# A change to a kernel

A Trainium2 kernel in raw Bass. Each change is traced through the code before it is run; then its result is given, and at the end why.

## The inputs

From the reference program:

~~~python
D_MODEL = 2048
BATCH = 1
SEQ = 256
DEPTH = 1
HEAD_DIM = 128
N_ATTN_HEADS = 8
ATTN_WIDTH = N_ATTN_HEADS * HEAD_DIM
N_CONV_GROUPS = 8
CONV_CH = N_CONV_GROUPS * HEAD_DIM
MIX_WIDTH = ATTN_WIDTH + CONV_CH
IN_COLS = 3 * ATTN_WIDTH + 2 * CONV_CH
CONV_K = 31
MOBA_BLOCK = 256
MOBA_TOPK = 3
Q_CHUNK = 128
D_FF = -(-8 * D_MODEL // (3 * 256)) * 256
N_MOD = 6
RMS_EPS = 1e-6
LN_EPS = 1e-5
NEG_INF = -1e30
CHUNK = 64
N_META = 16
D_ATTN = D_MODEL // 2
ATTN_HEADS = D_ATTN // HEAD_DIM
POOL_WINDOWS = (2, 4, 8, 16)
N_POOL_GROUPS = len(POOL_WINDOWS)
D_POOL = D_MODEL // 2
POOL_GROUP_DIM = D_POOL // N_POOL_GROUPS
D_FF_2 = 11 * D_MODEL // 4
CONV_WIDTH = 3
Q_BLOCK = 128
EPS = 1e-6
SPLIT_SIZES = (D_ATTN, D_ATTN, D_ATTN, ATTN_HEADS, D_POOL, D_MODEL, D_MODEL)
SPLIT_IDX = tuple(int(i) for i in np.cumsum(SPLIT_SIZES)[:-1])
D_IN = sum(SPLIT_SIZES)
F_OFF = 3 * D_ATTN
_drawn_inputs = setup_inputs
def setup_inputs(seed=0):
    out = dict(first_inputs(seed))
    for name, value in second_inputs(seed + 1).items():
        if name != "x":
            out[name + "_2"] = value
    return out
def setup_inputs(seed=0):
    import zlib
    import numpy as np
    out = dict(_drawn_inputs(seed))
    spreads = {}
    factors = {'mix_pre_g': 7.378,
     'mix_post_g': 7.185,
     'conv_b': 4.908,
     'conv_ln_g': 7.377,
     'conv_ln_b': 8.0,
     'ffn_pre_g': 5.957,
     'ffn_post_g': 7.903,
     'mix_pre_g_2': 3.217,
     'mix_post_g_2': 11.642,
     'ffn_pre_g_2': 9.057,
     'ffn_conv_b_2': 21.383,
     'ffn_post_g_2': 65.15}
    for name, (base, spread) in spreads.items():
        noise = np.random.default_rng([zlib.crc32(name.encode()), seed]).standard_normal(out[name].shape)
        drawn = base * np.exp(spread * noise) if base else spread * noise
        out[name] = __import__('jax').numpy.asarray(drawn.astype(out[name].dtype))
    for name, factor in factors.items():
        out[name] = (out[name] * factor).astype(out[name].dtype)
    return out
~~~

## The kernel

This version passes the check below. Parts that the changes do not touch are left out, as marked.

~~~python
import numpy as np
import concourse.bass as bass
from concourse import mybir
from contextlib import ExitStack, contextmanager
D = 2048
KT = D // 128
SEQ, META = 256, 16
ALL = SEQ + META
LIVE0 = META - 2
LIVE = ALL - LIVE0
HD, HEADS = 128, 8
DA = HD * HEADS
AT = DA // 128
CONV_K = 31
F = 5632
FT = F // 128
CHUNK = 512
NCHUNK = F // CHUNK
# ... lines 19 to 21 left out
RING = 4
# ... lines 23 to 28 left out
FFN_HALVES = NCHUNK * 24
HALVES = 112 + FFN_HALVES + 2 + 64 + 96 + 2 + 32 + FFN_HALVES
POOL_X = [kt % 3 != 2 and kt < KT - 1 for kt in range(KT)]
ADA_ROW = [(2, a) for a in range(KT)] + [(3 + r // 3, 3 * b + r % 3) for b in range(4) for r in range(6)] \
    + [(3 + r // 4, 12 + r % 4) for r in range(8)] + [(5, a) for a in range(KT)]
ADA_RING = 4
# ... lines 35 to 41 stand in the diff
        self.c, self.i, self.per, self.c0 = start, None, 0, 0
    def enter(self, i, per):
        self.i, self.per, self.c0 = i, per, self.c
    def leave(self, trips):
        assert self.c - self.c0 == self.per, (self.c - self.c0, self.per)
        self.c, self.i = self.c0 + self.per * trips, None
    def at(self, mult=1, add=0):
        base = self.c * mult + add
        return base if self.i is None or not self.per else self.i * (self.per * mult) + base
    def div(self, d, mult, add):
        base = (self.c // d) * mult + add
        if self.i is None or not self.per:
            return base
        assert self.per % d == 0
        return self.i * (self.per // d * mult) + base
    def mod(self, d):
        assert self.i is None or self.per % d == 0
        return self.c % d
    def next(self, n=1, mult=1, add=0):
        self.c += n
        return self.at(mult, add)
class Banks:
    def __init__(self):
        self.had, self.pair, self.read = [Count(), Count()], 0, None
# ... lines 66 to 70 left out
        b, self.read = self.bank(), self.had[self.pair].at(1, 2)
# ... lines 72 to 80 left out
def loop(eng, trips, *counts):
    flat = []
    for c, per in counts:
        if isinstance(c, Banks):
            flat += [(c.had[0], (per + 1) // 2), (c.had[1], per // 2)]
        else:
            flat.append((c, per))
    counts = flat
    with eng.Fori(0, trips) as i:
        for c, per in counts:
            c.enter(i, per)
        yield i
    for c, _ in counts:
        c.leave(trips)
def ds(start, size=1):
    return bass.ds(start, size)
def build(nc, tokens, params, conv_taps, f_bias, ada_w, w_in, w_out, w_gate, w_up, w_down, w_in_2, w_f_2,
# ... lines 98 to 101 left out
    with ctx:
        base = (nc.sbuf_base + 31) // 32 * 32
        sizes = dict(raw=RING * 4096, hi=RING * 4096, lo=RING * 4096, xt=KT * ALL * 4,
                     hhi=KT * ALL * 4, hlo=KT * ALL * 4, r1=KT * ALL * 4, r2=38400, r3=40960)
        at, region = 0, {}
# ... lines 107 to 119 left out
        def sem(name):
            return ctx.enter_context(nc.semaphore(name))
# ... lines 122 to 131 left out
        y1 = place("y1", "hhi", 0, [128, KT, ALL])
# ... lines 133 to 142 left out
        acc_b = place("acc_b", "r2", 27136, [128, D])
# ... lines 144 to 159 left out
        ada_raw = place("ada_raw", "r3", 0, [128, ADA_RING, D])
        acc = place("acc", "r3", ADA_RING * 8192, [128, D])
# ... lines 162 to 174 left out
        mask = sb("mask", [128, QSUM])
# ... lines 176 to 179 left out
        cact = sb("cact", [128, KT])
# ... lines 181 to 200 left out
        bank_free = [sem(f"bank_free{n}") for n in range(4)]
        c_loaded, rows_loaded = sem("c_loaded"), sem("rows_loaded")
        consts = sem("consts")
        cact_ready = sem("cact_ready")
# ... lines 205 to 214 stand in the diff
        coef_ready = sem("coef_ready")
        sq_ready = sem("sq_ready")
        sq_used = sem("sq_used")
# ... lines 218 to 223 left out
        h_ready = sem("h_ready")
# ... lines 225 to 227 left out
        y_zero = sem("y_zero")
# ... lines 229 to 233 left out
        s_done = sem("s_done")
        v_done = sem("v_done")
        soft = sem("soft")
# ... lines 237 to 260 left out
        def _(sp):
            halves = Count()
            def half(src):
                slot = halves.mod(RING)
                sp.wait_ge(lo_ready, halves.at(1, 1))
                sp.dma_start(raw[:, slot].rearrange("p t n -> p (t n)"), src).then_inc(raw_loaded[slot], 16)
# ... lines 267 to 277 left out
            for part in (1, 0):
                with loop(sp, 4, (pre, 4)) as i:
                    rows = [sp.snap(i * 512 + n * 128) for n in range(4)]
                    for n in range(4):
                        slot = pre.mod(4)
                        sp.wait_ge(pre_used, pre.at(1, 1))
                        sp.dma_start(ada_pre[:, slot], ada_w[ds(rows[n], 128), part * D:(part + 1) * D])\
                          .then_inc(pre_loaded[slot], 16)
# ... lines 286 to 300 left out
            def ffn(gate, up, up0, down):
                for n in range(2):
                    k_tiles(gate, n)
                for n in range(2):
                    k_tiles(up, up0 + n)
                with loop(sp, NCHUNK - 1, (halves, 24)) as i:
                    gates = [sp.snap(i * 2 + 2 + n) for n in range(2)]
                    ups = [sp.snap(i * 2 + up0 + 2 + n) for n in range(2)]
                    chunk = sp.snap(i)
                    for n in gates:
                        k_tiles(gate, n)
                    down_rows(down, chunk)
                    for n in ups:
                        k_tiles(up, n)
                down_rows(down, NCHUNK - 1)
# ... lines 316 to 345 left out
            for j in range(4):
                for kt in range(4 * j, 4 * j + 4):
                    wait_x(sp, kt, 3, x_ready, x_added)
                sp.dma_start(out[:, 4 * j:4 * j + 4, :], xt[:, 4 * j:4 * j + 4, SB]).then_inc(stored, 16)
            sp.wait_ge(stored, 64)
        @block.gpsimd
        def _(gp):
            gp.memset(ident[:, :], 0.0).then_inc(consts, 1)
            gp.memset(ones[:, :], 1.0).then_inc(consts, 1)
            gp.memset(eps[:, 0:1], 1e-6).then_inc(consts, 1)
            gp.memset(eps[:, 1:2], 1e-5).then_inc(consts, 1)
            gp.wait_ge(consts, 4)
            gp.affine_select(out=ident[:, :], in_=ident[:, :], compare_op=ALU.not_equal, fill=1.0,
                             base=0, pattern=[[-1, 128]], channel_multiplier=1).then_inc(consts, 1)
            gp.memset(mask[:, :], 0.0).then_inc(consts, 1)
            gp.wait_ge(consts, 6)
            m = mask[:, 0:512].rearrange("p (j k) -> p j k", j=2)
            gp.affine_select(out=m, in_=m, compare_op=ALU.is_ge, fill=NEG, base=0,
                             pattern=[[128, 2], [-1, SEQ]], channel_multiplier=1).then_inc(consts, 1)
            def ada_load(a):
                slot, (part, kt) = ADA_SLOT[a], ADA_ROW[a]
# ... lines 367 to 373 stand in the diff
                for kt in range(KT):
                    if POOL_X[kt]:
                        gp.wait_ge(y_scaled, n * KT + kt + 1)
                        gp.tensor_tensor(xt[:, kt, cols], xt[:, kt, cols], src[:, kt, cols], ALU.add).then_inc(x_added, 1)
            def sum_squares(before, width):
                for kt in range(KT):
                    gp.wait_ge(sq_ready, before + kt + 1)
                    if kt == 0:
                        gp.tensor_copy(rstd[:, 0:width], sq[:, 0, 0:width]).then_inc(sq_used, 1)
                    else:
                        gp.wait_ge(sq_used, before + kt)
                        gp.tensor_tensor(rstd[:, 0:width], rstd[:, 0:width], sq[:, kt % 2, 0:width], ALU.add)\
                          .then_inc(sq_used, 1)
# ... lines 387 to 414 stand in the diff
            gp.memset(mask[:, :], 0.0).then_inc(consts, 1)
            gp.memset(u2[:, :, 0:META], 0.0).then_inc(pads, 1)
            gp.memset(lf[0][:, 0:256], 0.0).then_inc(pads, 1)
            gp.memset(lf[1][:, 0:256], 0.0).then_inc(pads, 1)
            gp.wait_ge(consts, 8)
            for j in range(3):
                m = mask[0:QT, QO[j]:QO[j] + QW[j]]
                gp.affine_select(out=m, in_=m, compare_op=ALU.is_ge, fill=NEG, base=LIVE0 + QT * j,
                                 pattern=[[-1, QW[j]]], channel_multiplier=1).then_inc(consts, 1)
            gp.tensor_scalar(pick[:, :], ident[0:HEADS, 0:HEADS], -1.0 / SCALE, 0.0, ALU.mult, ALU.add)\
              .then_inc(consts, 1)
            gp.wait_ge(consts, 12)
            with loop(gp, 4) as i:
                gp.wait_ge(s_done, i * 2 + HEADS)
                for o in range(2):
                    gp.tensor_copy(sel[:, o, :], pick[:, ds(i * 2 + o)].to_broadcast([HEADS, QT]))\
# ... lines 431 to 433 left out
            gp.wait_ge(h_ready, 4 * KT)
            gp.memset(y[:, :, SB], 0.0).then_inc(y_zero, 1)
# ... lines 436 to 438 left out
        def _(act):
            halves, done, banks = Count(), Count(RING), Banks()
            def convert():
                if halves.i is None and halves.c >= HALVES:
                    return
                slot = halves.mod(RING)
                act.wait_ge(raw_loaded[slot], halves.div(RING, 16, 16))
                act.wait_ge(half_used, halves.at(1, 1))
                act.activation(w_hi[:, slot], raw[:, slot], ACT.Copy).then_inc(hi_ready, 1)
# ... lines 448 to 466 left out
            act.activation(cact[:, :], ccol, ACT.Silu).then_inc(cact_ready, 1)
            act.wait_ge(rows_loaded, 64)
            sqs, terms = Count(), Count()
            def square(src, cols, kt):
                if sqs.c >= 2:
                    act.wait_ge(sq_used, sqs.at(1, -1))
# ... lines 473 to 482 left out
            def squares_of_sums(src, cols, first, n_halves):
                for o in range(2):
                    act.wait_ge(bank_free[first + o], banks.read)
                    square(src, cols, n_halves + o)
            def root(width, n=D, summed=None):
                if summed is None:
                    act.wait_ge(sq_used, sqs.at())
                else:
                    act.wait_ge(sum_ready, summed)
                act.activation(stat[:, 0:width], bank[:, B_N, 0:width], ACT.Sqrt, scale=1.0 / n,
                               bias=eps[:, 0:1] if n == D else eps[:, 1:2]).then_inc(root_ready, 1)
            def h_tile(kt, cols, shift=None):
                act.wait_ge(term_ready, terms.next())
                if shift is None:
                    act.activation(h_hi[:, kt, cols], y[:, kt, cols], ACT.Copy).then_inc(h_hi_ready, 1)
# ... lines 498 to 503 left out
            cens = Count()
            squares(xt, SB)
            act.wait_ge(consts, 5)
            root(SEQ)
            act.wait_ge(mod_ready, 2)
            for kt in range(KT):
# ... lines 510 to 526 stand in the diff
                        for o in range(2):
                            act.wait_ge(bank_free[2 + o], banks.free())
                            act.activation(sigg[:, o], bank[:, b + o, 0:SEQ], ACT.Sigmoid).then_inc(bank_free[b + o], 1)
                done.next(4)
                banks.close()
            vs, masked, pts, outs = Count(), Count(), Count(), Count()
            def exps(sm, tiles, v_parts):
                act.wait_ge(v_done, vs.next())
                for dst, src in v_parts:
                    act.activation(dst, src, ACT.Copy).then_inc(v_copied, 1)
                act.wait_ge(p_masked, masked.next())
                for rows, o, w, j in tiles:
                    act.activation(sm[0:rows, o:o + w], sm[0:rows, o:o + w], ACT.Exp, bias=mx[0:rows, j:j + 1],
                                   accum_out=rs[0:rows, j:j + 1]).then_inc(p_exp, 1)
            def copy_pt(parts):
                act.wait_ge(pt_done, pts.next())
                for dst, src in parts:
                    act.activation(dst, src, ACT.Copy).then_inc(pt_copied, 1)
            def round_out(a_hi, head, width):
                act.wait_ge(o_done, outs.next())
                act.activation(a_hi[:, ds(head), 0:width], bank[:, B_P:B_P + 1, 0:width], ACT.Copy).then_inc(o_hi, 1)
            def attend(n, pair, sm, exp_tiles, v_parts, pt_parts, a_hi, width):
                if n == 4:
                    copy_pt(pt_parts)
                if n == 5:
                    round_out(a_hi, pair * 2, width)
                    act.wait_ge(v_done, vs.at(1, 1))
                if n in (2, 6):
                    exps(sm, exp_tiles, v_parts)
                if n == 8:
                    copy_pt(pt_parts)
                if n == 9:
                    round_out(a_hi, pair * 2 + 1, width)
# ... lines 560 to 566 stand in the diff
                    if pair is not None:
                        attend1(n, pair)
                    if n in (5, 8, 11):
                        act.wait_ge(half_used, done.next(4))
                        b = banks.close()
# ... lines 572 to 584 stand in the diff
                    attend1(n, 3)
                if n == 8:
                    attend1(9, 3)
                if 1 <= n <= 8:
                    act.wait_ge(half_used, done.next(1))
                    b = banks.close()
# ... lines 591 to 599 stand in the diff
                    root(SEQ, DA)
                    for t in range(AT):
                        act.wait_ge(ln_term, t + 1)
                        act.activation(cv[:, t, :], cv[:, t, :], ACT.Silu, bias=lnb[:, t:t + 1]).then_inc(ln_silu, 1)
                        act.wait_ge(ln_silu, t + 1)
                        act.activation(c_hi[:, t, SB], cv[:, t, :], ACT.Copy).then_inc(mix_hi, 1)
            done.next(8)
            for _ in range(8):
                banks.close()
            for j in range(8):
                convert()
                convert()
                if j:
                    squares_of_sums(y1, SB, b, 2 * j - 2)
# ... lines 614 to 621 left out
            taps, gelus, hids = Count(), Count(), Count()
            def gate1(i, b, t):
                for o in range(2):
                    act.activation(sg[:, t + o], bank[:, b + o, 0:SEQ], ACT.Silu).then_inc(bank_free[b + o], 1)
            def up1(i, b, t):
                for o in range(2):
                    act.wait_ge(bank_free[b + o], banks.read)
                    act.activation(hid_hi[:, t + o], hid[:, t + o], ACT.Copy).then_inc(hid_hi_ready, 1)
            def tap(dst, i, b, t, first):
                for o in range(2):
                    ch = i * 4 + (t + o + first)
                    act.activation(dst[:, t + o:t + o + 1, :], bank[:, b + o:b + o + 1, 0:SEQ], ACT.Identity,
                                   scale=pcol[:, 4, ds(ch)], bias=pcol[:, 3, ds(ch)]).then_inc(tap_ready, 1)
            def gate2(i, b, t):
                tap(sg, i, b, t, 0)
                for o in range(2):
                    act.wait_ge(bank_free[b + o], banks.read)
                    act.activation(sg[:, t + o], sg[:, t + o], ACT.Gelu_apprx_tanh).then_inc(gelu_ready, 1)
            def up2(i, b, t):
                tap(va, i, b, t, FT)
# ... lines 642 to 664 stand in the diff
                    if j:
                        squares_of_sums(y, SB, b, 2 * j - 2)
                    done.next(1)
# ... lines 668 to 674 stand in the diff
            def forget_gates(step):
                if step == 0:
                    act.wait_ge(half_used, done.next(2))
                    act.wait_ge(mod_ready, 6)
# ... lines 679 to 684 left out
                if step == 2:
                    act.activation(sc_in[:, :], sc_in[:, :], ACT.Exp, scale=-1.0).then_inc(f_step, 1)
                if step == 3:
                    act.activation(sc_in[:, :], sc_in[:, :], ACT.Ln, bias=1.0).then_inc(f_step, 1)
            every = slice(0, ALL)
            attend2 = lambda n, pair: attend(
# ... lines 691 to 720 left out
            def gate(dst, bias, tile):
                b = banks.close()
                for o in range(2):
                    act.activation(dst[:, o:o + 1], bank[:, b + o:b + o + 1, 0:LIVE], ACT.Sigmoid,
                                   bias=bias[:, ds(tile + o)]).then_inc(bank_free[b + o], 1)
            for n in range(10):
# ... lines 727 to 731 left out
                if 1 <= n <= 8:
                    act.wait_ge(d_ready, n)
                    act.activation(d_hi[:, n - 1], sq[:, (n - 1) % 2, 0:LIVE], ACT.Copy).then_inc(d_hi_ready, 1)
# ... lines 735 to 739 left out
            for g in range(4):
# ... lines 741 to 744 left out
                for o in range(2):
                    t = 2 * g + o
                    act.wait_ge(d_lo_ready if t < 2 else pl_lo_ready, AT if t < 2 else t - 1)
                    act.activation(sq[:, t % 2, 0:LIVE], bank[:, b + o, 0:LIVE], ACT.Copy, scale=pscale[:, t:t + 1])\
                       .then_inc(bank_free[b + o], 1)
                    act.wait_ge(bank_free[b + o], banks.read)
                    act.activation(pl_hi[:, t], sq[:, t % 2, 0:LIVE], ACT.Copy).then_inc(pl_hi_ready, 1)
            def mix(body):
                skip(2, 1)
                for o in range(2):
                    act.wait_ge(m_ready, ms.next())
                    act.activation(m_hi[:, ds(body * 2 + o)], gp_s[:, o:o + 1], ACT.Copy).then_inc(m_hi_ready, 1)
            with loop(act, 7, (halves, 12), (done, 12), (banks, 4), (ms, 2)) as i:
                mix(i)
                for n in range(2):
# ... lines 760 to 762 left out
                    if n == 1:
                        act.wait_ge(m_lo_ready, ms.at())
# ... lines 765 to 774 left out
            for b in range(4):
                act.wait_ge(bank_free[b], banks.had[b // 2].at(1, 1))
# ... lines 777 to 789 left out
            out_tiles(b, 14)
            squares_of_sums(y2, ST, b, 14)
            root(LIVE, summed=3)
# ... lines 793 to 799 stand in the diff
            def convert():
                if halves.i is None and halves.c >= HALVES:
                    return
                slot = halves.mod(RING)
                dve.wait_ge(hi_ready, halves.at(1, 1))
                dve.tensor_tensor(w_lo[:, slot], raw[:, slot], fp(w_hi[:, slot]), ALU.subtract).then_inc(lo_ready, 1)
                halves.next()
            def group(n=4):
                for _ in range(n):
# ... lines 809 to 811 left out
            def skip(n_halves, n_groups):
                for _ in range(n_halves):
# ... lines 814 to 825 left out
            def clear(dst):
                dve.memset(dst[:, :], 0.0).then_inc(acc_zero, 1)
                dve.wait_ge(acc_zero, zeros.next())
            def finish(part):
                dve.wait_ge(ada_sum, parts_done.next())
                dve.tensor_tensor(mod[:, part], bank[:, B_N, 496:512], adab[:, KT * part:KT * part + KT], ALU.add)\
                   .then_inc(mod_ready, 1)
            def mod_rows(dst, i):
                for n in range(4):
                    dve.wait_ge(pre_loaded[n], pre.div(4, 16, 16))
                    dve.wait_ge(pre_used, pre.at(1, 4))
                    dve.scalar_tensor_tensor(out=dst[:, :], in0=ada_pre[:, n], scalar=cact[:, ds(i * 4 + n)],
                                             in1=dst[:, :], op0=ALU.mult, op1=ALU.add).then_inc(pre_used, 1)
                    pre.next()
            def shift_term(kt):
                dve.scalar_tensor_tensor(out=y[:, ds(kt), SB], in0=xt[:, ds(kt), SB], scalar=coef[:, 0, ds(kt)],
                                         in1=rstd[:, 0:SEQ].rearrange("p (a n) -> p a n", a=1),
                                         op0=ALU.mult, op1=ALU.mult).then_inc(term_ready, 1)
            roots, hs, ys = (Count() for _ in range(3))
            def inverse(width):
                dve.wait_ge(root_ready, roots.at(1, 1))
# ... lines 847 to 852 left out
            def h_rest(kt, cols, shift=None):
                dve.wait_ge(h_hi_ready, hs.next())
                if shift is None:
                    dve.tensor_tensor(h_lo[:, kt, cols], y[:, kt, cols], fp(h_hi[:, kt, cols]), ALU.subtract)\
                       .then_inc(h_ready, 1)
                else:
                    dve.scalar_tensor_tensor(out=h_lo[:, kt, cols], in0=y[:, kt, cols], scalar=shift[:, kt:kt + 1],
                                             in1=fp(h_hi[:, kt, cols]), op0=ALU.add, op1=ALU.subtract)\
                       .then_inc(h_ready, 1)
# ... lines 862 to 868 left out
            def residual(src, cols, scale):
                width = cols.stop - cols.start
                def add(kt):
                    if POOL_X[kt]:
                        return
                    dve.wait_ge(y_scaled, ys.at(1, kt + 1))
                    dve.tensor_tensor(xt[:, kt, cols], xt[:, kt, cols], src[:, kt, cols], ALU.add).then_inc(x_ready, 1)
                for kt in range(KT):
                    dve.scalar_tensor_tensor(out=src[:, kt, cols], in0=src[:, kt, cols], scalar=scale[:, kt:kt + 1],
                                             in1=rstd[:, 0:width], op0=ALU.mult, op1=ALU.mult).then_inc(y_scaled, 1)
                    if kt:
                        add(kt - 1)
                add(KT - 1)
                ys.next(KT)
                n = ys.c // KT
                dve.wait_ge(x_ready, n * (KT - sum(POOL_X)))
                dve.wait_ge(x_added, n * sum(POOL_X))
            dve.wait_ge(cact_ready, 1)
# ... lines 887 to 894 left out
            dve.scalar_tensor_tensor(out=coef[:, 0], in0=mod[:, 1], scalar=1.0, in1=g_mix1,
                                     op0=ALU.add, op1=ALU.mult).then_inc(coef_ready, 1)
# ... lines 897 to 910 left out
            dve.wait_ge(h_ready, KT)
            dve.memset(upad[:, :, 0:CONV_K - 1], 0.0).then_inc(conv_step, 1)
            steps = Count(1)
            def conv(t, first, last):
                def u(j):
                    return upad[:, ds(t), j:j + SEQ]
                w = lambda j: cwt[:, ds(t), j]
                dst = (cv[:, ds(t), :], cvb[:, :].rearrange("p (a n) -> p a n", a=1))
                for j in range(first, last):
                    if j in (0, 1, CONV_K):
                        dve.wait_ge(conv_step, steps.at())
                    else:
                        dve.wait_ge(conv_step, steps.at(1, -1))
                    if j == 0:
                        op = dve.tensor_scalar(dst[0], u(0), w(0), cb[:, ds(t)], ALU.mult, ALU.add)
                    elif j == 1:
                        op = dve.tensor_scalar(dst[1], u(1), w(1), None, ALU.mult)
                    elif j < CONV_K:
                        op = dve.scalar_tensor_tensor(out=dst[j % 2], in0=u(j), scalar=w(j), in1=dst[j % 2],
                                                      op0=ALU.mult, op1=ALU.add)
                    else:
# ... lines 932 to 948 stand in the diff
                a = banks.close()
                for o in range(2):
# ... lines 951 to 972 stand in the diff
            def softmax_max(sm, parts, tiles, rows):
                dve.wait_ge(s_done, scored.next())
                for o, w, src in parts:
                    dve.scalar_tensor_tensor(out=sm[0:rows, o:o + w], in0=src, scalar=SCALE, in1=mask[0:rows, o:o + w],
                                             op0=ALU.mult, op1=ALU.add).then_inc(soft, 1)
                dve.wait_ge(soft, soft_n.next(len(parts)))
                for o, w, j in tiles:
                    dve.reduce_max(mx[0:rows, j:j + 1], sm[0:rows, o:o + w], AX.X).then_inc(soft, 1)
                dve.wait_ge(soft, soft_n.next(len(tiles)))
                n = len(tiles)
                dve.tensor_scalar(mx[0:rows, 0:n], mx[0:rows, 0:n], -1.0, None, ALU.mult).then_inc(p_masked, 1)
            def softmax_norm(sm, tiles, rows):
                n = len(tiles)
                dve.wait_ge(p_exp, exped.next(n))
                dve.reciprocal(rs[0:rows, 0:n], rs[0:rows, 0:n]).then_inc(soft, 1)
                dve.wait_ge(soft, soft_n.next())
                for o, w, j in tiles:
                    dve.tensor_scalar(sm[0:rows, o:o + w], sm[0:rows, o:o + w], rs[0:rows, j:j + 1], None, ALU.mult)\
                       .then_inc(p_ready, 1)
            def out_rest(a_hi, a_lo, head, width):
                dve.wait_ge(o_hi, outs.next())
                dve.tensor_tensor(a_lo[:, ds(head), 0:width], bank[:, B_P:B_P + 1, 0:width],
                                  fp(a_hi[:, ds(head), 0:width]), ALU.subtract).then_inc(o_lo, 1)
            def attend(n, pair, sm, parts, tiles, rows, a_hi, a_lo, width):
                if n in (5, 9):
                    out_rest(a_hi, a_lo, pair * 2 + n // 9, width)
                if n in (1, 5):
                    softmax_max(sm, parts, tiles, rows)
                if n in (3, 7):
# ... lines 1002 to 1008 stand in the diff
                    if pair is not None:
# ... lines 1010 to 1027 stand in the diff
                    dve.tensor_tensor(dst[:, first + o, SB], dst[:, first + o, SB], bank[:, b + o, 0:SEQ], ALU.add)\
                       .then_inc(bank_free[b + o], 1)
            for n in range(16):
                convert()
                if n <= 8:
                    attend1(n, 3)
                if n == 8:
                    attend1(9, 3)
                if n < 8:
# ... lines 1037 to 1043 stand in the diff
                    done.next(8)
                    for _ in range(8):
                        banks.close()
                if n >= 9:
                    dve.wait_ge(half_used, done.next())
                    add_group(y1, 2 * (n - 9))
                if n == 9:
                    dve.wait_ge(mu_sum, 1)
                    dve.tensor_scalar(stat[:, 0:SEQ], bank[:, B_N, 0:SEQ], 1.0 / DA, None, ALU.mult).then_inc(stat_ready, 1)
                    dve.wait_ge(stat_ready, 1)
                    for t in range(AT):
                        dve.tensor_tensor(cv[:, t, :], cv[:, t, :], stat[:, 0:SEQ], ALU.subtract).then_inc(cen_ready, 1)
                if n == 11:
                    inverse(SEQ)
                    for t in range(AT):
                        dve.scalar_tensor_tensor(out=cv[:, t, :], in0=cv[:, t, :], scalar=lng[:, t:t + 1],
                                                 in1=rstd[:, 0:SEQ], op0=ALU.mult, op1=ALU.mult).then_inc(ln_term, 1)
# ... lines 1061 to 1074 left out
            dve.tensor_tensor(coef[:, 1], mod[:, 2], g_mixp1, ALU.mult).then_inc(coef_ready, 1)
            dve.scalar_tensor_tensor(out=coef[:, 2], in0=mod[:, 4], scalar=1.0, in1=g_ffn1,
                                     op0=ALU.add, op1=ALU.mult).then_inc(coef_ready, 1)
# ... lines 1078 to 1082 left out
            hids, taps, nexts, gelus = (Count() for _ in range(4))
            def rest(t):
                for o in range(2):
                    dve.wait_ge(hid_hi_ready, hids.next())
                    dve.tensor_tensor(hid_lo[:, t + o], hid[:, t + o], fp(hid_hi[:, t + o]), ALU.subtract)\
                       .then_inc(hid_lo_ready, 1)
            def down(with_ada, with_mod=False):
                dve.wait_ge(y_zero, 1 if with_ada else 2)
                for j in range(8):
                    if with_mod and j == 2:
                        finish(5)
                        dve.wait_ge(mod_ready, 6)
                        dve.tensor_tensor(coef[:, 3], mod[:, 5], g_ffnp1, ALU.mult).then_inc(coef_ready, 1)
# ... lines 1096 to 1099 left out
            def gate1(i, t):
                skip(4, 1)
            def up1(i, t):
# ... lines 1103 to 1109 left out
            def more_taps(dst, i, b, t, first):
                for k in (1, 2):
                    for o in range(2):
                        if k == 1:
                            dve.wait_ge(tap_ready, taps.next())
                        else:
                            dve.wait_ge(tap_next, nexts.at(1, o + 1))
                        ch = i * 4 + (t + o + first)
                        dve.scalar_tensor_tensor(out=dst[:, t + o:t + o + 1, :], in0=bank[:, b + o:b + o + 1, k:k + SEQ],
                                                 scalar=pcol[:, 4 + k, ds(ch)], in1=dst[:, t + o:t + o + 1, :],
                                                 op0=ALU.mult, op1=ALU.add)\
                           .then_inc(tap_next if k == 1 else bank_free[b + o], 1)
                nexts.next(2)
            def gate2(i, t):
                more_taps(sg, i, group(), t, 0)
            def up2(i, t):
                b = group()
                more_taps(va, i, b, t, FT)
                for o in range(2):
                    dve.wait_ge(bank_free[b + o], banks.read)
                    dve.wait_ge(gelu_ready, gelus.next())
                    dve.tensor_tensor(hid[:, t + o], va[:, t + o], sg[:, t + o], ALU.mult).then_inc(hid_ready, 1)
                rest(t)
            def ffn(gate, up, n_taps, with_ada):
# ... lines 1134 to 1145 stand in the diff
            inverse(SEQ)
            residual(y, SB, coef[:, 3])
            inverse(ALL)
            h_tiles(slice(0, ALL), g_mix2)
# ... lines 1150 to 1154 left out
            for n in range(9):
                dve.wait_ge(scan, n + 1)
                a, b, s = lf[n % 2], lf[(n + 1) % 2], 1 << n
                dve.tensor_tensor(b[:, 256:], a[:, 256:], a[:, 256 - s:256 + ALL - s], ALU.add).then_inc(scan, 1)
# ... lines 1159 to 1167 left out
            dve.wait_ge(consts, 11)
# ... lines 1169 to 1275 left out
        def _(pe):
            halves, banks = Count(), Banks()
            def half(x_hi, x_lo, kts, width, first, last, fixed=None):
                slot = halves.mod(RING)
# ... lines 1280 to 1316 left out
            def ada_total(acc):
# ... lines 1318 to 1320 left out
                mm.then_inc(ada_sum, 1)
            pe.wait_ge(consts, 5)
# ... lines 1323 to 1342 left out
            def turn_p(n_tiles, parts):
                pe.wait_ge(p_ready, probs_n.next(n_tiles))
                for dst, src in parts:
                    rows = src.shape[0]
# ... lines 1347 to 1372 left out
            def heads1(attended):
                banks.pair = 0
                v_ready = banks.had[0].at(1, 1)
                for n in range(12):
                    if attended:
# ... lines 1378 to 1384 stand in the diff
            with loop(pe, 3, (halves, 12), (banks, 3), (probs_n, 4), (ptc, 2), (vtc, 2)):
                heads1(True)
            v_ready = banks.had[0].at(1, 1)
            for n in range(16):
                if n <= 8:
# ... lines 1390 to 1396 stand in the diff
                    pe.wait_ge(conv_step, 1 + AT * (CONV_K + 1))
                    pe.wait_ge(mod_ready, 3)
                    for t in range(AT):
                        mm = pe.matmul(bank[:, B_N, 0:SEQ], ones[:, :], cv[:, t, :], start=t == 0, stop=t == AT - 1)
# ... lines 1401 to 1403 left out
                if n == 10:
                    channel_sums(SEQ, AT)
                if n == 0:
                    pe.wait_ge(o_lo, HEADS // 2)
# ... lines 1408 to 1414 stand in the diff
                for q in range(2):
                    quarter(q, c_hi, c_lo, SB, AT, ready=(mix_ready, 0))
            pe.wait_ge(mod_ready, 5)
            squares_summed(SEQ)
            channel_sums(SEQ)
            downs = Count()
            def ffn(cols, h_base, with_ada):
                def chunk(ready=None):
                    for g in range(2):
                        product(h_hi, h_lo, cols, ready=ready)
                def down():
                    pe.wait_ge(hid_lo_ready, downs.next(4))
                    for j in range(8):
                        half(lambda kt: hid_hi[:, kt], lambda kt: hid_lo[:, kt], range(4), SEQ, True, True)
                chunk((h_ready, h_base))
                chunk()
                with loop(pe, NCHUNK - 1, (halves, 24), (banks, 12), (downs, 4)):
                    chunk()
                    down()
                    chunk()
                pe.wait_ge(hid_lo_ready, downs.next(4))
                for j in range(8):
                    half(lambda kt: hid_hi[:, kt], lambda kt: hid_lo[:, kt], range(4), SEQ, True, True)
                    if j == 0 and with_ada:
                        pe.wait_ge(ada_used, 64)
                        ada_total(acc)
                pe.wait_ge(mod_ready, 6)
                squares_summed(SEQ)
# ... lines 1443 to 1488 left out
            for h in range(2):
                slot = halves.mod(RING)
# ... lines 1491 to 1528 left out
def laid_out(a):
    def part(*vectors):
        cols = columns(*vectors)
# ... lines 1532 to 1536 left out
    cols = np.stack([
        part(a["ada_b"], a["c"], a["pool_scale_2"]),
        part(a["mix_pre_g"], a["mix_post_g"], a["ffn_pre_g"], a["ffn_post_g"],
             a["conv_ln_g"], a["conv_ln_b"], a["conv_b"]),
        part(a["mix_pre_g_2"], a["mix_post_g_2"], a["ffn_pre_g_2"], a["ffn_post_g_2"],
             b_in_2[:f0], b_in_2[u0:]),
# ... lines 1543 to 1567 left out
~~~

## The check

Each version is built for the chip and then run in the instruction-level simulator with its race detector on. The run must end, and the outputs must be finite and agree with the reference within bounds. A version can fail by a data race, a semaphore race, a deadlock, NaN or inf, wrong values, a read of memory that it has not written, or a refusal by the build. The simulator fills memory that was never written with NaN and refuses most reads of bytes that still belong to an earlier tile.

## Change 1, to the kernel above

~~~diff
--- before.py
+++ after.py
@@ -35,7 +35,6 @@
 ADA_SLOT = [a % 4 for a in range(KT)] + [r % 3 for r in range(24)] + [r % 4 for r in range(8)] \
     + [a % 4 if a < KT - (NCHUNK - 1) else 0 for a in range(KT)]
 ADA_TAIL = (0, 1, 3, 4, 6, 7, 9, 10)
-DVE_COL = 1664
 SB, ST = slice(META, ALL), slice(LIVE0, ALL)
 class Count:
     def __init__(self, start=0):
@@ -205,10 +204,7 @@
         pre_loaded = [sem(f"pre_loaded{n}") for n in range(4)]
         pre_used = sem("pre_used")
         ada_loaded = [sem(f"ada_loaded{n}") for n in range(ADA_RING)]
-        ada_scaled = sem("ada_scaled")
         ada_used = sem("ada_used")
-        ada_rest = sem("ada_rest")
-        rest_zero = sem("rest_zero")
         acc_zero = sem("acc_zero")
         ada_sum = sem("ada_sum")
         mod_ready = sem("mod_ready")
@@ -367,7 +363,6 @@
                 before = [b for b in range(a) if ADA_SLOT[b] == slot]
                 if before:
                     gp.wait_ge(ada_used, before[-1] + 1)
-                    gp.wait_ge(ada_rest, min(before[-1] + 1, 3 * KT))
                 gp.dma_start(ada_raw[:, slot], ada_w[128 * kt:128 * kt + 128, part * D:(part + 1) * D])\
                   .then_inc(ada_loaded[slot], 16)
             def residual(src, cols, n):
@@ -387,28 +382,14 @@
             gp.wait_ge(ada_sum, 2)
             for a in range(ADA_RING):
                 ada_load(a)
-            for a in range(4 * KT):
-                part, kt = ADA_ROW[a]
-                cols = slice(0, DVE_COL if part < 5 else D)
-                dst = acc_b if part == 3 else acc
-                if kt == 0:
-                    if part == 4:
-                        gp.wait_ge(ada_sum, 3)
-                    if part == 5:
-                        sum_squares(KT + AT, SEQ)
-                        residual(y1, SB, 0)
-                        gp.wait_ge(h_ready, 2 * KT)
-                        gp.memset(y[:, :, SB], 0.0).then_inc(y_zero, 1)
-                        gp.wait_ge(ada_sum, 5)
-                    gp.memset(dst[:, cols], 0.0).then_inc(acc_zero, 1)
-                    gp.wait_ge(acc_zero, part + 1)
-                gp.wait_ge(ada_scaled, a + 1)
-                if a:
-                    gp.wait_ge(ada_used, a)
-                gp.tensor_tensor(dst[:, cols], dst[:, cols], ada_raw[:, ADA_SLOT[a], cols], ALU.add).then_inc(ada_used, 1)
-                for b in range(ADA_RING, 4 * KT):
-                    if a == max(x for x in range(b) if ADA_SLOT[x] == ADA_SLOT[b]):
-                        ada_load(b)
+            for a in range(ADA_RING, 3 * KT + 4):
+                ada_load(a)
+            sum_squares(KT + AT, SEQ)
+            residual(y1, SB, 0)
+            gp.wait_ge(h_ready, 2 * KT)
+            gp.memset(y[:, :, SB], 0.0).then_inc(y_zero, 1)
+            for a in range(3 * KT + 4, 4 * KT):
+                ada_load(a)
             sum_squares(3 * KT + AT, SEQ)
             residual(y, SB, 1)
             gp.wait_ge(h_ready, 3 * KT)
@@ -510,17 +491,9 @@
                 h_tile(kt, SB, mod[:, 0])
                 if kt % 4 == 3 and kt < 4 * LEAD:
                     convert()
-            slot_loads = [Count() for _ in range(ADA_RING)]
-            act.wait_ge(cact_ready, 1)
-            def ada_row(kt, slot):
-                act.wait_ge(ada_loaded[slot], slot_loads[slot].next(1, 16))
-                act.activation(ada_raw[:, slot], ada_raw[:, slot], ACT.Copy, scale=cact[:, ds(kt)])\
-                   .then_inc(ada_scaled, 1)
-            with loop(act, 4, (halves, 8), (done, 8), (banks, 2), *((c, 1) for c in slot_loads)) as i:
+            with loop(act, 4, (halves, 8), (done, 8), (banks, 2)):
                 for n in range(8):
                     convert()
-                    if n % 2:
-                        ada_row(i * 4 + n // 2, n // 2)
                     if n == 4:
                         act.wait_ge(half_used, done.next(4))
                         b = banks.close()
@@ -560,7 +533,7 @@
             attend1 = lambda n, pair: attend(n, pair, sm1, [(128, 0, SEQ, 0), (128, SEQ, SEQ, 1)],
                                              [(v_t1[:, :, :], quarters(B_V, 2))],
                                              [(p_t1[:, :], bank[:, B_P, 0:384])], a1_hi, SEQ)
-            def heads1(body, pair):
+            def heads1(pair):
                 banks.pair = 0
                 for n in range(12):
                     convert()
@@ -572,13 +545,9 @@
                         for o in range(2):
                             act.activation(qkv1[:, n // 4 + n // 11 - 1, o], bank[:, b + o, 0:SEQ], ACT.Copy)\
                                .then_inc(bank_free[b + o], 1)
-                    if n % 2 == 0:
-                        k = n // 2
-                        ada_row(body * 3 + k if k < 3 else (body + 1) * 3 + (k - 6), k % 3)
-            heads1(0, None)
-            with loop(act, 3, (halves, 12), (done, 12), (banks, 3), (vs, 2), (masked, 2), (pts, 2), (outs, 2),
-                      *((c, 2) for c in slot_loads[:3])) as i:
-                heads1(i + 1, i)
+            heads1(None)
+            with loop(act, 3, (halves, 12), (done, 12), (banks, 3), (vs, 2), (masked, 2), (pts, 2), (outs, 2)) as i:
+                heads1(i)
             for n in range(16):
                 convert()
                 if n <= 8:
@@ -591,9 +560,6 @@
                     for o in range(2):
                         act.activation(y1[:, 2 * n - 2 + o, SB], bank[:, b + o, 0:SEQ], ACT.Copy)\
                            .then_inc(bank_free[b + o], 1)
-                if n in ADA_TAIL:
-                    k = ADA_TAIL.index(n)
-                    ada_row(12 + k % 4, k % 4)
                 if n == 9:
                     squares(cv, slice(0, SEQ), AT, (cen_ready, cens))
                 if n == 11:
@@ -642,23 +608,16 @@
                 for o in range(2):
                     act.wait_ge(hid_ready, hids.next())
                     act.activation(hid_hi[:, t + o], hid[:, t + o], ACT.Copy).then_inc(hid_hi_ready, 1)
-            def ffn(gate, up, n_hids, with_ada, n_sum):
+            def ffn(gate, up, n_hids, n_sum):
                 def chunk(i, read):
                     for g in range(2):
                         read(i, group(), 2 * g)
                 first = (gate, 0), (gate, 2), (up, 0), (up, 2)
-                a = 0
                 for read, t in first:
                     read(0, group(), t)
-                    for n in range(with_ada * (2 - t // 2)):
-                        ada_row(a, ADA_SLOT[3 * KT + a])
-                        a += 1
-                with loop(act, NCHUNK - 1, (halves, 24), (done, 24), (banks, 12), (hids, n_hids),
-                          (slot_loads[0], with_ada)) as i:
+                with loop(act, NCHUNK - 1, (halves, 24), (done, 24), (banks, 12), (hids, n_hids)) as i:
                     chunk(i + 1, gate)
                     skip(8, 8)
-                    if with_ada:
-                        ada_row(i + a, 0)
                     chunk(i + 1, up)
                 for j in range(8):
                     convert()
@@ -668,7 +627,7 @@
                     b = banks.close()
                 squares_of_sums(y, SB, b, 14)
                 root(SEQ, summed=n_sum)
-            ffn(gate1, up1, 0, 1, 2)
+            ffn(gate1, up1, 0, 2)
             squares(xt, slice(0, ALL), update=1)
             root(ALL)
             h_tiles(slice(0, ALL))
@@ -793,7 +752,7 @@
             squares(xt, ST, update=2)
             root(LIVE)
             h_tiles(ST)
-            ffn(gate2, up2, 4, 0, 4)
+            ffn(gate2, up2, 4, 4)
         @block.vector
         def _(dve):
             halves, done, banks = Count(), Count(RING), Banks()
@@ -932,17 +891,27 @@
                         op = dve.tensor_tensor(dst[0], dst[0], dst[1], ALU.add)
                     op.then_inc(conv_step, 1)
                     steps.next()
+            rows, slot_loads = Count(), [Count() for _ in range(ADA_RING)]
+            def ada_row(dst, slot, kt, first=False):
+                dve.wait_ge(ada_loaded[slot], slot_loads[slot].next(1, 16))
+                if first:
+                    op = dve.tensor_scalar(dst[:, :], ada_raw[:, slot], cact[:, kt:kt + 1], None, ALU.mult)
+                else:
+                    dve.wait_ge(ada_used, rows.at())
+                    op = dve.scalar_tensor_tensor(out=dst[:, :], in0=ada_raw[:, slot], scalar=cact[:, ds(kt)],
+                                                  in1=dst[:, :], op0=ALU.mult, op1=ALU.add)
+                op.then_inc(ada_used, 1)
+                rows.next()
             def gated(body, tile):
                 if tile is not None:
                     for o in range(2):
                         dve.wait_ge(bank_free[2 + o], banks.had[1].at(1, 1))
                 for n in range(8):
                     convert()
-                    if n in (2, 4, 6):
-                        rest_row(acc, n // 2 - 1)
+                    if n % 2:
+                        ada_row(acc, n // 2, body * 4 + n // 2, tile is None and n == 1)
                     if tile is not None:
                         conv(tile, 4 * n, 4 * n + 4)
-                rest_row(acc, 3)
                 dve.wait_ge(half_used, done.next(8))
                 g = banks.close()
                 g_read = banks.read
@@ -951,22 +920,10 @@
                     dve.wait_ge(bank_free[g + o], g_read)
                     dve.tensor_tensor(upad[:, ds(body * 2 + o), CONV_K - 1:], bank[:, a + o:a + o + 1, 0:SEQ],
                                       sigg[:, o:o + 1], ALU.mult).then_inc(bank_free[a + o], 1)
-            rests, rest_zeros = Count(), Count()
-            def clear_rest(dst):
-                dve.memset(dst[:, DVE_COL:], 0.0).then_inc(rest_zero, 1)
-                dve.wait_ge(rest_zero, rest_zeros.next())
-            def rest_row(dst, slot):
-                dve.wait_ge(ada_scaled, rests.at(1, 1))
-                if rests.c:
-                    dve.wait_ge(ada_rest, rests.at())
-                dve.tensor_tensor(dst[:, DVE_COL:], dst[:, DVE_COL:], ada_raw[:, slot, DVE_COL:], ALU.add)\
-                   .then_inc(ada_rest, 1)
-                rests.next()
-            clear_rest(acc)
             gated(0, None)
-            with loop(dve, 3, (halves, 8), (done, 8), (banks, 2), (steps, CONV_K + 1), (rests, 4)) as i:
+            with loop(dve, 3, (halves, 8), (done, 8), (banks, 2), (steps, CONV_K + 1), (rows, 4),
+                      *((c, 1) for c in slot_loads)) as i:
                 gated(i + 1, i)
-            clear_rest(acc_b)
             for o in range(2):
                 dve.wait_ge(bank_free[2 + o], banks.had[1].at(1, 1))
             scored, soft_n, exped, outs = (Count() for _ in range(4))
@@ -1002,7 +959,7 @@
                     softmax_norm(sm, tiles, rows)
             attend1 = lambda n, pair: attend(n, pair, sm1, [(0, 512, bank[:, B_S, :])], [(0, SEQ, 0), (SEQ, SEQ, 1)],
                                              128, a1_hi, a1_lo, SEQ)
-            def heads1(pair, tile):
+            def heads1(body, pair, tile):
                 banks.pair = 0
                 for n in range(12):
                     convert()
@@ -1010,18 +967,17 @@
                         attend1(n, pair)
                     if n == 6 and pair is None:
                         finish(2)
-                        clear_rest(acc)
                     if n % 2:
                         k = n // 2
-                        rest_row(acc if k >= 3 else acc_b, k % 3)
+                        ada_row(acc if k >= 3 else acc_b, k % 3, body * 3 + k % 3, pair is None and k % 3 == 0)
                     conv(tile, min(3 * n, 2 * n + 8), min(3 * n + 3, 2 * n + 10))
                 done.next(12)
                 for _ in range(3):
                     banks.close()
-            heads1(None, 3)
+            heads1(0, None, 3)
             with loop(dve, 3, (halves, 12), (done, 12), (banks, 3), (steps, CONV_K + 1), (scored, 2), (soft_n, 8),
-                      (exped, 4), (outs, 2), (rests, 6)) as i:
-                heads1(i, i + 4)
+                      (exped, 4), (outs, 2), (rows, 6), *((c, 2) for c in slot_loads[:3])) as i:
+                heads1(i + 1, i, i + 4)
             def add_group(dst, first):
                 b = banks.close()
                 for o in range(2):
@@ -1037,7 +993,7 @@
                     conv(AT - 1, 4 * n, 4 * n + 4)
                 if n - 1 in ADA_TAIL:
                     k = ADA_TAIL.index(n - 1)
-                    rest_row(acc if k >= 4 else acc_b, k % 4)
+                    ada_row(acc if k >= 4 else acc_b, k % 4, 12 + k % 4)
                 if n == 14:
                     finish(3)
                 if n == 8:
@@ -1134,12 +1090,18 @@
                 def chunk(i, read):
                     for g in range(2):
                         read(i, 2 * g)
-                chunk(0, gate)
-                chunk(0, up)
+                a = 0
+                for read, t in (gate, 0), (gate, 2), (up, 0), (up, 2):
+                    read(0, t)
+                    for n in range(with_ada * (2 - t // 2)):
+                        ada_row(acc, ADA_SLOT[3 * KT + a], a, a == 0)
+                        a += 1
                 with loop(dve, NCHUNK - 1, (halves, 24), (done, 24), (banks, 12), (hids, 4), (taps, 2 * n_taps),
-                          (nexts, 2 * n_taps), (gelus, n_taps)) as i:
+                          (nexts, 2 * n_taps), (gelus, n_taps), (rows, with_ada), (slot_loads[0], with_ada)) as i:
                     chunk(i + 1, gate)
                     down(with_ada)
+                    if with_ada:
+                        ada_row(acc, 0, i + a)
                     chunk(i + 1, up)
                 down(with_ada, bool(with_ada))
             ffn(gate1, up1, 0, 1)
@@ -1378,7 +1340,6 @@
                         attend1(n, v_ready)
                     elif n == 5:
                         pe.wait_ge(ada_used, 16)
-                        pe.wait_ge(ada_rest, 16)
                         ada_total(acc)
                     quarter(n % 4, h_hi, h_lo, SB)
             heads1(False)
@@ -1390,7 +1351,6 @@
                     attend1(n, v_ready)
                 if n == 13:
                     pe.wait_ge(ada_used, 44)
-                    pe.wait_ge(ada_rest, 44)
                     pe.wait_ge(ln_term, 1)
                     ada_total(acc_b)
                 if n == 8:
@@ -1408,7 +1368,6 @@
                 half(lambda kt: a1_hi[:, kt, :], lambda kt: a1_lo[:, kt, :],
                      range(n // 8 * 4, n // 8 * 4 + 4), SEQ, True, True)
             pe.wait_ge(ada_used, 48)
-            pe.wait_ge(ada_rest, 48)
             pe.wait_ge(mod_ready, 4)
             ada_total(acc)
             for j in range(8):
~~~

### Trace

1. Hunks in order.
- Constants: `DVE_COL` goes.
- Semaphores: `ada_scaled`, `ada_rest`, `rest_zero` go.
- GpSimd `ada_load`: the `ada_rest` wait goes; `ada_used` alone guards `ada_raw` slots.
- GpSimd body: memsets and adds go; it only loads rows 4..51, does `sum_squares`, `residual`, the `y` memset, then loads rows 52..63.
- ACT: `ada_row` and its counts leave the gated loop, `heads1`, the tail and `ffn`; signatures shrink.
- DVE: a new `ada_row(dst, slot, kt, first)` reads `ada_raw`, `cact`, writes `acc`/`acc_b`, increments `ada_used`; it replaces `rest_row`/`clear_rest` in `gated`, `heads1` and the tail, and is new in `ffn`.
- PE: three `ada_rest` waits go.

2. Operand legality and values. `first` issues `tensor_scalar(dst, ada_raw[:, slot], cact[:, kt:kt+1], None, ALU.mult)`, the form `conv` already uses at j=1. The others issue `scalar_tensor_tensor(... scalar=cact[:, ds(kt)], in1=dst ...)`, the form of `mod_rows`. Shapes are [128, D] on both sides, the scalar [128, 1], all SBUF. `acc` and `ada_raw` rows span all 128 partitions, so no two inputs start in different quadrants. The algebra equals scale-then-add; ACT no longer scales in place, so nothing is scaled twice.

3. Is `cact` written before DVE reads it? ACT writes it with `.then_inc(cact_ready, 1)`, and DVE has `dve.wait_ge(cact_ready, 1)` ahead of all this. The removed ACT wait belonged to the removed reader.

4. Row, column and slot mapping.
- Gated: n=1,3,5,7 gives slots 0..3 and kt = body*4+n//2; rows 0..15 have slot a%4. Trip i=2 has body 3, kt 12..15. Matches.
- `heads1`: k=0..5; `ADA_ROW` gives (3+k//3, 3b+k%3), slot k%3. The code uses `acc_b` for k<3, `acc` otherwise, kt body*3+k%3. Bodies 0..3 give kt 0..11. Matches.
- Tail: k=0..7 at n=1,2,4,5,7,8,10,11; `acc_b` for k<4, kt 12+k%4, slot k%4. Matches rows 40..47.
- `ffn`: `2 - t//2` gives 2,1,2,1, so a ends at 6. Slots from `ADA_SLOT[48+a]` are 0,1,2,3,0,1. KT-(NCHUNK-1)=6, so later rows have slot 0; the loop's ten trips take kt 6..15 at slot 0. Matches.

5. Counters. `rows`: 4 in gated(0), then 3 trips of 4, giving 16; 6 then 3 of 6, giving 40; tail 8, giving 48; ffn 6 plus 10, giving 64. Each loop lists `(rows, per)` with 4, 6 and `with_ada`, satisfying `leave`. `slot_loads`: one per slot per gated body; 2 for slots 0..2 in `heads1`; slot 0 once per ffn trip. Every slot's k-th use waits 16·k, e.g. slot 0 in gated trip i=1: 16 + 16 + 16 = 48 for row 8, its third load. In the second ffn call per is 0: `at` returns the base and `leave` asserts 0 == 0.

6. Does read-after-write on the accumulator hold? The Trainium skill's VectorE page warns that program order does not make a same-engine read-after-write safe. Here the non-first branch has `dve.wait_ge(ada_used, rows.at())`, which is the count of all earlier rows, so the previous write is complete. Closed for alternating `acc_b`/`acc` rows as well.

7. The first rows skip that wait; are their write-after-read hazards covered? Four places.
- Row 0 into `acc`: DVE waits `ada_loaded[0]` ≥ 16, and that DMA is issued after `gp.wait_ge(ada_sum, 2)`, so both earlier totals have read their accumulators.
- Row 16 into `acc_b` (k=0): the same chain covers the start-up totals; between them nothing printed uses `acc_b`, though other tenants of region r2 are in left-out lines.
- Row 19 into `acc` (k=3, n=7): `finish(2)` runs at n==6 and waits `ada_sum` for the third total, which read `acc`. PE issues that total at its n==5 after `ada_used` ≥ 16, already met by the gated rows, so no cycle arises either.
- Row 48 into `acc`: the part 4 total must be finished. `pe.wait_ge(mod_ready, 5)` stands before PE's `squares_summed`, and only `finish` is seen to bump `mod_ready`. Its fifth call waits the fifth `ada_sum`; DVE reads `mod[:, 4]` for `coef[:, 2]` before ffn.

8. Can PE read an accumulator half-summed, or with later rows mixed in? At 16, `acc` holds all of part 2, and the rows 17, 18, 19 counts touch `acc_b` until finish(2). At 44 the rows are 0..43; `acc_b` got its 16th row at index 43, and rows 44..47 go to `acc`. At 48 `acc` holds part 4 in full. At 64 part 5 is complete: its last row falls in trip i=9, after `down`, before the last `up` chunk. Increments come from one engine, whose queue the skill gives as strict FIFO, and non-first rows wait in any case. One engine now raises `ada_used`, as one did before.

9. Can a load overwrite a slot still being read? `ada_load(b)` waits `ada_used` ≥ previous row in the slot + 1. Row 16: slot 0, previous 12, waits 13. Row 43: slot 3, previous 15, waits 16. Row 52: previous 48, waits 49. Row 54: previous 52, waits 53. Since `ada_used` rises after DVE read the row, and DVE waited that slot's DMA first, two DMAs on one `ada_loaded[slot]` never overlap.

10. Deadlock through GpSimd's order? Loads 4..51 need at most row 47 used (48), which DVE reaches in the tail at n=11 with its own needs already loaded. Then `sum_squares(KT + AT, SEQ)` and `residual(y1, SB, 0)` come at the position the old part==5 branch had, with rows 48..51 in flight. The `h_ready` ≥ 2*KT wait precedes ffn on DVE. DVE then uses row 48 without needing the later loads; row 52 is loaded after that and consumed at up,0. Row 63 waits row 62, consumed in trip 8. `down` needs `y_zero` ≥ 1, raised before load 52. No cycle. The removed `gp.wait_ge(ada_sum, 5)` guarded only the deleted `acc` memset.

11. Did `acc_zero` keep its meaning? GpSimd raised it beyond 2; the printed waiters are DVE's `clear` at start-up, with `zeros.next()`, and the deleted GpSimd waits. Closed.

12. Dangling names. ACT `ffn(gate, up, n_hids, n_sum)` is called as `(gate1, up1, 0, 2)` and `(gate2, up2, 4, 4)`; no `with_ada` remains inside. The gated loop without `as` no longer uses i, and ACT's `heads1(pair)` has no `body`. DVE `heads1(0, None, 3)` and `(i + 1, i, i + 4)` fit. `rows` is shadowed only as a parameter in the softmax helpers and in `attend`. Left-out lines could still use a removed name or rebind `rows`; that cannot be read here.

13. Reuse of region r3 after ffn. The last reader of `ada_raw` is now DVE's row 63, followed by `ada_used` 64, the PE total, `finish(5)` and `mod_ready` 6, which PE waits for before going on. ACT and GpSimd now touch these bytes less, so no chain is lost among the printed lines.

14. Weighing. No fault was met. The riskiest new access is the unguarded first write of row 48 into `acc`, closed by `pe.wait_ge(mod_ready, 5)` together with `finish`'s wait on `ada_sum`; next is row 19, closed by `finish(2)` at n==6. The remainder of doubt lies in left-out placements in r2 and in names. The forecast is that the version passes.

Verdict before the run: it passes the check (chance of passing: 90 in 100).

### Result

The version failed with a data race.

~~~text
RaceCondition: Single-core race (core 0)
READ(mask) without proper synchronization with prior op WRITE(mask) which is Pool instruction #12, but this READ is only synchronized with Pool instructions through #11.
Prior Instruction I-1369 :  PL TensorScalarAffineSelect out=[dt.float32@mask_set:[[656, 128], [1, 512]]] in=[R[Pool_val_-246811958_1370], dt.float32@mask_set:[[656, 128], [1, 512]]] base=0 pattern=[[128, 2], [-1, 256]] channel_multiplier=1 compare_op=AluOpType.is_ge fill_value=nan  update:S[consts]++1
Current Instruction I-5226 : DVE TensorScalarPtr wait:S[s_done]>=R[DVE_tmp_5223] out=[dt.float32@sm1_67_set:[[512, 128], [1, 512]]] in=[dt.float32@bank_set+2048:[[4096, 128], [1, 512]], 0.08838834764831845, dt.float32@mask_set:[[656, 128], [1, 512]]] op0=AluOpType.mult reverse0=False op1=AluOpType.add reverse1=False apply_transpose=False is_tensor_scalar_addr=False is_scalar_tensor_tensor=True is_tensor_tensor_scan=False negate_second_output=False  update:S[soft]++1
~~~

## Trying a fix

The message says that the DVE's `scalar_tensor_tensor` in `softmax_max`, which waits only on `s_done`, reads `mask` unordered with Pool instruction #12, the `affine_select` that raises `consts` to 7. The DVE is ordered with Pool only through #11. Before the change, Pool's adds raised `ada_used` after that write; PE waited for 16, made the total and raised `ada_sum`, on which `finish(2)` waits. The replacement by `ada_row` moved those increments to the DVE, so `ada_used` no longer carries Pool's write. The remaining `ada_loaded` waits follow DMAs that Pool issued after waiting only for `consts` 6. A repair must order the DVE after count 7. One wait before `heads1(0, None, 3)` covers every first-layer softmax; the second layer already has `dve.wait_ge(consts, 11)`, while PE and ACT wait for 5.

~~~diff
--- before.py
+++ after.py
@@ -975,4 +975,5 @@
                 for _ in range(3):
                     banks.close()
+            dve.wait_ge(consts, 7)
             heads1(0, None, 3)
             with loop(dve, 3, (halves, 12), (done, 12), (banks, 3), (steps, CONV_K + 1), (scored, 2), (soft_n, 8),
~~~

Count 7 includes the `affine_select` on `mask`, so all first-layer reads follow it. Pool raises it without needing the DVE, so no deadlock arises. Increment 8 is raised by the same engine after the counted seven, and after `residual(y, SB, 1)` has waited for the DVE's `y_scaled`, so the wait adds no semaphore race. The remaining risk is another ordering that the removed Pool and ACT increments carried, perhaps in left-out lines; the printed ones appear covered. Chance of passing: 85 in 100.

The patched version passed the check.

The run confirms that counting the select's increment cures the fault, in the simulator, as the patched version was not run on a chip. "after waiting only for `consts` 6" is too narrow: Pool also waits for `ada_sum` 2 and, from row 4 on, `ada_used`; neither covers the select. No part of the change is given up. The first `heads1` runs no softmax, so the wait could also stand after it.

## Why change 1 failed

The deciding rule is on the Trainium skill's GPSIMD page: completion of a Pool instruction releases what waits on its semaphore, and issuing a later instruction does not show it. Before the change, Pool's own row additions, queued behind the select, carried its completion to DVE. On a chip the select is issued before the row loads that DVE waits for; whether stale bytes would appear was not run.

The trace in hindsight. Step 8 passed the spot: "One engine now raises `ada_used`, as one did before." It checked the counts and not whose completion the semaphore certified.

Step 13 then claimed "no chain is lost among the printed lines", which looked only at region r3 and is false beyond it. Step 14 left its doubt to left-out lines, while the lost chain ran through printed ones, and its forecast of a pass was wrong. No step visited `mask`. Step 1 listed the deleted Pool additions, yet nothing asked what else followed from their increments.

The printed code showed it: Pool writes `mask`, and `softmax_max` reads it with only `dve.wait_ge(s_done, scored.next())` in front.

The mapping and counters of steps 4 and 5 hold.

To carry over. When a semaphore's increments move from one engine to another, list every other buffer the old engine read or wrote earlier, and check that each conflicting later access from another engine is still ordered after it through some chain of waits. For the race detector, a DMA issued later from the same queue does not certify an earlier Pool compute write, unless Pool waited for that write's completion or drained before it issued the DMA.
